# A change to a kernel

A Trainium2 kernel in raw Bass. Each change is traced through the code before it is run; then its result is given, and at the end why.

## The inputs

From the reference program:

~~~python
D_MODEL = 1024
BATCH = 1
SEQ = 512
DEPTH = 2
ATT_HEADS = 8
ATT_KV_HEADS = 2
HEAD_DIM = 64
IDX_HEADS = 8
IDX_DIM = 64
TOPK_MAX = 256
Q_BLOCK = 128
ROPE_THETA = 10000.0
RWKV_HEADS = 4
RWKV_HEAD = 64
RWKV_DECAY_LORA = 32
RWKV_A_LORA = 32
RWKV_MV_LORA = 32
RWKV_GATE_LORA = 64
RWKV_GN_EPS = 64e-5
GDN_HEADS = 4
GDN_HEAD = 64
GDN_CONV = 4
GDN_CHUNK = 64
D_FF = 2816
NORM_EPS = 1e-6
ATT_W = ATT_HEADS * HEAD_DIM
KV_W = ATT_KV_HEADS * HEAD_DIM
RWKV_W = RWKV_HEADS * RWKV_HEAD
GDN_W = GDN_HEADS * GDN_HEAD
MIX_W = ATT_W + RWKV_W + GDN_W
ATT_SPLITS = (ATT_W, KV_W, KV_W, IDX_HEADS * IDX_DIM, IDX_DIM, IDX_HEADS)
RWKV_SPLITS = (RWKV_W, RWKV_W, RWKV_W, RWKV_DECAY_LORA, RWKV_A_LORA, RWKV_GATE_LORA)
GDN_SPLITS = (GDN_W, GDN_W, GDN_W, GDN_W, GDN_HEADS, GDN_HEADS)
RWKV_IN = sum(RWKV_SPLITS)
GROUP_SPLITS = (sum(ATT_SPLITS), RWKV_IN, sum(GDN_SPLITS))
IN_W = sum(GROUP_SPLITS)
GRID_W = 64
CTX_LEN = 256
N_EVEN = (DEPTH + 1) // 2
N_ODD = DEPTH // 2
def setup_inputs(seed=0):
    out = dict(first_inputs(seed))
    for name, value in second_inputs(seed + 1).items():
        if name != "x":
            out[name + "_2"] = value
    return out
def setup_inputs(seed=0):
    import zlib
    import numpy as np
    out = dict(_drawn_inputs(seed))
    spreads = {}
    factors = {'att_q_norm': 8.0,
     'att_k_norm': 8.0,
     'rwkv_a0': 3.08,
     'rwkv_gn_w': 5.625,
     'rwkv_gn_b': 5.206,
     'rwkv_v0': 8.0,
     'rwkv_v_down': 7.233,
     'rwkv_v_up': 7.099,
     'gdn_o_norm': 4.679,
     'ctx_2': 6.401,
     'ada_b_2': 2.751,
     'norm1_g_2': 2.783,
     'norm2_g_2': 4.311,
     'q_norm_g_2': 8.0,
     'kv_norm_g_2': 8.0,
     'q_gain_2': 8.0,
     'k_gain_2': 8.0}
    for name, (base, spread) in spreads.items():
        noise = np.random.default_rng([zlib.crc32(name.encode()), seed]).standard_normal(out[name].shape)
        drawn = base * np.exp(spread * noise) if base else spread * noise
        out[name] = __import__('jax').numpy.asarray(drawn.astype(out[name].dtype))
    for name, factor in factors.items():
        out[name] = (out[name] * factor).astype(out[name].dtype)
    return out
~~~

## The kernel

This version passes the check below. Parts that the changes do not touch are left out, as marked.

~~~python
from contextlib import ExitStack
import numpy as np
import concourse.bass as bass
from concourse import mybir
P = 128
T = 512
D = 1024
KD = D // P
FF = 2816
NF = FF // P
DEPTH = 2
TB = T // P
CTX = 256
TK = T + CTX
HD = 64
QKD = 96
NORM_EPS = 1e-6
RING = 4
FFN_ORDER = (7, 4, 5, 6, 0, 1, 2, 3)
TILE = 1024
# ... lines 21 to 28 left out
PHASES = []
for _layer in range(DEPTH):
    PHASES += [(f"ffn{2 * _layer}", 66), (f"att_in{_layer}", ATT_TILES), (f"rec_in{_layer}", REC_TILES),
               (f"mix_out{_layer}", KD), (f"ffn{2 * _layer + 1}", 66)]
PHASES += [("mla_in", 18), ("mla_q", 4), ("mla_kv", 3), ("mla_out", KD), ("ffn4", 66),
           ("dft_group", 1), ("dft_time", 4), ("fourier_out", KD), ("ffn5", 66)]
BASE = {}
N_TILES = 0
for _name, _n in PHASES:
# ... lines 38 to 43 stand in the diff
PARAMS = [("ffn_g", 6 * KD), ("mix_g", 4 * KD), ("ada_b", ADA_TILES)]
for _layer in range(DEPTH):
    PARAMS += [(f"mu{_layer}", 7)] + [(f"{n}{_layer}", 2) for n in ("w0", "a0", "k_k", "k_a", "r_k", "gn_w", "gn_b")]
# ... lines 47 to 51 left out
for _name, _n in PARAMS:
# ... lines 53 to 57 left out
CONSTS = [("ident", P), ("ones", P), ("ones_head", P), ("rot", P), ("cos", T), ("sin", T), ("strict", P), ("incl", P),
          ("causal_neg", P), ("decay_neg", P), ("sel_pair", 2 * P), ("sel_head", 4 * P), ("eps", 4), ("levels", N_LEVELS * P)]
CONSTS_2 = [("rot2", P), ("cos2", T), ("sin2", T)]
CONST_AT = {}
N_CONSTS = 0
for _name, _n in CONSTS:
# ... lines 64 to 67 left out
for _name, _n in CONSTS_2:
    CONST2_AT[_name] = N_CONSTS_2
    N_CONSTS_2 += _n
EPS_NORM, EPS_L2, EPS_GN, EPS_ONE = range(4)
GN_EPS = 64e-5
L2_EPS = 1e-12
NEG = -1e30
TAKEN = -3e38
TOPK = 128
ROW_WI, ROW_B, ROW_A = 0, 32, 64
# ... lines 78 to 85 stand in the diff
        S = {}
        def sem(*names):
            for name in names:
                S[name] = ctx.enter_context(nc.semaphore(name))
# ... lines 90 to 93 left out
        w_hi = sb("w_hi", [P, RING, TILE], F32R)
# ... lines 95 to 100 left out
        rtok_room = sb("rtok", [P, TB + 1])
        rtok, unused = rtok_room[:, 0:TB], rtok_room[:, TB:TB + 1]
        head_tok = sb("head_tok", [P, 96])
        ada = sb("ada", [P, 2, ADA_TILES])
        gmod = sb("gmod", [P, 2, KD])
# ... lines 106 to 112 left out
        with nc.sbuf_tensor("w_raw", [P, RING, TILE], F32) as w_raw:
            pass
        w_lo = sb("w_lo", [P, RING, TILE], F32R)
        with nc.sbuf_tensor("core_mem", [P, 16, T], F32) as core_mem:
# ... lines 117 to 123 left out
        with ExitStack() as mla_scope:
            def rounded(name, shape):
                return mla_scope.enter_context(nc.sbuf_tensor(name, shape, F32R))
# ... lines 127 to 130 left out
        with ExitStack() as fourier_scope:
            g_hi = fourier_scope.enter_context(nc.sbuf_tensor("g_hi", [P, 16, T], F32R))
            g_lo = fourier_scope.enter_context(nc.sbuf_tensor("g_lo", [P, 16, T], F32R))
        mem = sb("mem", [P, 48, T])
        ps = ctx.enter_context(nc.psum_tensor("ps", [P, 8, T], F32))
        def const(name, lo=0, n=P):
            return consts[:, CONST_AT[name] + lo:CONST_AT[name] + lo + n]
        def param(name, c=0, n=1):
            return params[:, PARAM_AT[name] + c:PARAM_AT[name] + c + n]
# ... lines 140 to 144 left out
        def eps(which):
            return const("eps", which, 1)
# ... lines 147 to 198 left out
        INDEX_PAIRS = [(n, c) for n in (3, 2, 1) for c in range(4)]
        FIRST_INDEX_TILE = 6
        def index_pair(tile):
# ... lines 202 to 208 stand in the diff
                return h_hi, h_lo
            return a_lo[:, 6:6 + KD, :], a_lo[:, 6 + KD:6 + 2 * KD, :]
        def raw_banks(name):
            return 4, 5
# ... lines 213 to 223 stand in the diff
        def probs_unit(i):
            return core_mem[:, S_P + i, :] if i < 2 else sq[:, i - 2, :]
        N_PAIRS = len(ITEMS) // 2
# ... lines 227 to 233 left out
        ctx_sq = flat2[:, 12 * T:12 * T + KD * CTX].rearrange("p (k t) -> p k t", k=KD)
# ... lines 235 to 238 left out
        consts2 = flat2[:, 4 * T:4 * T + N_CONSTS_2]
# ... lines 240 to 244 left out
        MLA_ORDER = (0, 1, 2, 6, 7, 8, 3, 4, 5, *range(9, 18))
        LATENT_BANKS = ((0, None), (1, None), (3, None), (4, 6), (5, 7), (4, 6))
        Q_UNITS, K_UNITS, V_UNITS = 8, KB, KB
# ... lines 248 to 284 left out
        def ada_col(layer, part, k, which=0):
            q = (6 * layer + part) * KD + k
            return ada[:, which, q:q + 1]
        def ada_cols(layer, part, which=0):
            q = (6 * layer + part) * KD
            return ada[:, which, q:q + KD]
        x_loaded = [ctx.enter_context(nc.semaphore(f"x_loaded{s}")) for s in range(2)]
        w_loaded = [ctx.enter_context(nc.semaphore(f"w_loaded{s}")) for s in range(RING)]
        ada_loaded = [ctx.enter_context(nc.semaphore(f"ada_loaded{s}")) for s in range(2)]
        sem("basics_loaded", "consts_loaded", "w_hi_ready", "w_lo_ready", "w_used", "out_stored")
        sem("sq_ready", "ss_ready", "std_ready", "rtok_ready", "rstd_ready", "hf_ready", "h_hi_ready", "h_ready", "x_ready")
        sem("sq_added", "raw_hi", "raw_lo", "raw_used", "raw_scaled", "raw_evened")
        sem("silu_ready", "af_ready", "a_hi_ready", "a_ready", "down_added")
        sem("cond_loaded", "cond_ready", "ada_used")
        sem("dve_order", "act_order")
        sem("ap_ready", "conv_act_v", "gates_moved", "beta_spread", "g_spread", "dt_spread")
        sem("proj_out", "rot_ready", "roped", "head_sq", "head_sum", "head_std", "head_inv", "head_spread", "head_done")
        sem("wi_ready", "v_ready", "v_out", "index_ready", "relu_ready", "score_added", "bonus_taken")
        sem("s_ready", "max_ready", "p_ready", "p_turned", "pt_out", "pv_done", "o_taken", "ot_ready", "y_att_out")
        sem("shifted", "lora_in", "lora_ready", "gates_ready", "decay_in", "decay_ready", "kk_in", "vf_moved", "vd_ready", "vd_out",
            "vu_ready", "v_gate", "bonus_in", "bonus_sum", "rwkv_ready", "turned", "turned_out")
        sem("conv_ready", "sp_in", "sp_ln", "g_ready", "beta_ready", "g_turned", "g_taken", "spread_taken", "eg_ready", "dt_ready",
            "kd_ready", "gdn_ready")
# ... lines 308 to 317 stand in the diff
            first, last = 2 * P, CONST_AT["eps"]
            half = KD // 2
            x_t = io["x_t"].rearrange("(k p) t -> p k t", p=P)
            sp.dma_start(x[:, 0:half, :], x_t[:, 0:half, :]).then_inc(x_loaded[0], 16)
            sp.dma_start(consts[:, 0:first], io["consts"][:, 0:first]).then_inc(S["basics_loaded"], 16)
            levels, merge = CONST_AT["levels"], CONST_AT["levels"] + SMALL_LEVEL * P
            sp.dma_start(consts[:, last:levels], io["consts"][:, last:levels]).then_inc(S["basics_loaded"], 16)
            sp.dma_start(params[:, :], io["params"]).then_inc(S["basics_loaded"], 16)
            sp.dma_start(x[:, half:, :], x_t[:, half:, :]).then_inc(x_loaded[1], 16)
            for s in range(RING):
                sp.dma_start(w_raw[:, s, :], io["tiles"][s]).then_inc(w_loaded[s], 16)
            sp.dma_start(consts[:, first:last], io["consts"][:, first:last]).then_inc(S["consts_loaded"], 16)
            sp.dma_start(consts[:, levels:], io["consts"][:, merge:merge + P]).then_inc(S["consts_loaded"], 16)
            sp.dma_start(lora[:, :, :], io["lora"].rearrange("l p n -> p l n")).then_inc(S["consts_loaded"], 16)
            sp.dma_start(v_down[:, :, :], io["v_down"].rearrange("(c p) n -> p c n", p=P)).then_inc(S["consts_loaded"], 16)
# ... lines 333 to 351 stand in the diff
                sp.wait_ge(S["gates_moved"], 32 * l + 16)
                sp.wait_ge(S["bonus_sum"], l + 1)
                for h in range(4):
                    sp.dma_start(core_mem[HD * (h % 2):HD * (h % 2) + HD, R_SQ + h // 2, :], gates[0, h].partition_broadcast(HD)).then_inc(S["beta_spread"], 16)
                sp.wait_ge(S["g_ready"], l + 1)
                sp.dma_start(gates[1], soft).then_inc(S["gates_moved"], 16)
                sp.wait_ge(S["gates_moved"], 32 * l + 32)
                sp.wait_ge(S["bonus_taken"], l + 1)
                for h in range(4):
                    sp.dma_start(sil[HD * (h % 2):HD * (h % 2) + HD, h // 2, :], gates[1, h].partition_broadcast(HD)).then_inc(S["g_spread"], 16)
                sp.wait_ge(S["conv_ready"], l + 1)
                for h in range(4):
                    sp.dma_start(mem[:, 20:24, blk(2 * (h % 2) + h // 2)], gates[1, h].rearrange("(n t) -> n t", t=P).partition_broadcast(P)).then_inc(S["dt_spread"], 16)
            start = RING
            for l in range(DEPTH):
                stop = BASE[f"mix_out{l}"] + RING
                load_tiles(start, stop)
                spread_gates(l)
                start = stop
# ... lines 371 to 388 stand in the diff
            def due(name, n=1):
                seen[name] = seen.get(name, 0) + n
                return seen[name]
            def link(ins):
                ins.then_inc(S["act_order"], 1)
                act.wait_ge(S["act_order"], due("act_order"))
            def round_tile(t, i=None, step=RING):
                if i is None and t >= stream_tiles:
                    return
                turn = t // RING + 1
                act.wait_ge(w_loaded[t % RING], 16 * turn if i is None else 16 * i + 16 * turn)
                nc.scalar.activation(w_hi[:, t % RING, :], w_raw[:, t % RING, :], ACT.Copy).then_inc(S["w_hi_ready"], 1)
            def square_x(n, k, updates):
                if updates:
                    act.wait_ge(S["x_ready"], KD * (updates - 1) + n + 1)
                else:
                    act.wait_ge(x_loaded[k // (KD // 2)], 16)
                norms = seen.get("norms", 0)
                if n == 0 and norms:
                    act.wait_ge(S["ss_ready"], norms)
                if n > len(squares):
                    act.wait_ge(S["sq_added"], (KD - 2) * norms + n - len(squares))
                nc.scalar.activation(square_slot(n), x[:, k, :], ACT.Square).then_inc(S["sq_ready"], 1)
# ... lines 412 to 415 left out
            def raise_raw(name, k):
                nc.scalar.activation(raw_parts(name)[0][:, k, :], x[:, k, :], ACT.Copy, scale=raw_gain(name, k)).then_inc(S["raw_hi"], 1)
            def norm_raw(name, updates):
                order, base = raw_order(name), BASE[name]
                early, todo = seen.pop("early"), order[seen.pop("raw_early"):]
# ... lines 421 to 425 left out
                nc.scalar.activation(rtok[:, :], ps[:, 7, 0:TB], ACT.Sqrt, scale=1.0 / D, bias=eps(EPS_NORM)).then_inc(S["std_ready"], 1)
                for t in seen.pop("late_tiles"):
# ... lines 428 to 444 left out
            def norm_x(order, updates, between=None, shift=None):
                for n in range(seen.pop("early", 0), KD):
                    square_x(n, order[n], updates)
                    if not updates and 3 <= n < 5:
                        round_tile(n - 3)
                if between:
                    between()
                act.wait_ge(S["ss_ready"], due("norms"))
                nc.scalar.activation(rtok[:, :], ps[:, 7, 0:TB], ACT.Sqrt, scale=1.0 / D, bias=eps(EPS_NORM)).then_inc(S["std_ready"], 1)
                for t in seen.pop("late_tiles"):
                    round_tile(t)
                round_h(range(KD), shift)
# ... lines 457 to 465 left out
                seen["late_tiles"] = [base + KD - 1 + 4]
            def round_h(chunks, shift=None):
                for n, k in enumerate(chunks):
                    act.wait_ge(S["hf_ready"], due("hf_ready"))
                    if shift is None:
                        ins = nc.scalar.activation(h_hi[:, k, :], sil[:, n % 2, :], ACT.Copy)
                    else:
                        ins = nc.scalar.activation(h_hi[:, k, :], sil[:, n % 2, :], ACT.Identity, bias=shift(k))
                    ins.then_inc(S["h_hi_ready"], 1)
# ... lines 475 to 485 left out
            def ffn(n, order, updates, shift=None):
                name = f"ffn{n}"
                base, raw, after = BASE[name], name in RAW, RAW_NEXT.get(name)
# ... lines 489 to 541 left out
                seen["late_tiles"] = [down + NF - 2 + 4, down + NF - 1 + 4]
            act.wait_ge(S["basics_loaded"], 48)
            seen["late_tiles"] = range(2, RING)
# ... lines 545 to 733 left out
            def post(l, updates):
# ... lines 735 to 740 left out
                round_h((2, 3))
                act.wait_ge(S["head_spread"], due("head_spread"))
                head_roots(2, 2, 1.0 / HD, EPS_GN)
                round_h(range(4, KD))
                round_out(BASE[f"mix_out{l}"], updates, RAW_NEXT[f"mix_out{l}"])
            def mla(order, updates):
                base = BASE["mla_in"]
# ... lines 748 to 754 stand in the diff
                def latent(m):
                    bank, ctx_bank = LATENT_BANKS[m]
                    if m < 3:
                        nc.scalar.activation(cq_hi[:, m, :], ps[:, bank, :], ACT.Copy, scale=param("mla_qn", m))
# ... lines 759 to 778 left out
                        nc.scalar.activation(mem2[:, CTX_STD, 0:CTX], ps[:, 6, 0:CTX], ACT.Sqrt, scale=1.0 / D, bias=eps(EPS_NORM)).then_inc(S["ctx_std"], 1)
# ... lines 780 to 790 left out
                def norm_unit(u):
# ... lines 792 to 800 left out
                    bias = eps(EPS_NORM) if u < Q_UNITS else kpe_bias[:, n - TB:n - TB + 1]
# ... lines 802 to 830 left out
                scale = float(QKD ** -0.5)
# ... lines 832 to 842 left out
                round_h(range(KD))
                round_out(BASE["mla_out"], updates)
            def mla_outputs_out():
                t = due("ot") - 1
# ... lines 847 to 864 stand in the diff
                l = int(name[-1]) if name[-1].isdigit() else None
                if name.startswith("ffn"):
                    ffn(l, order, updates, (lambda k: ada_col(l - 4, 3, k)) if l >= 4 else None)
                    updates, order = updates + 1, FFN_ORDER
                if name == "ffn0":
                    act.wait_ge(S["consts_loaded"], 80)
                if name.startswith("rec_in"):
                    attention(l, order, updates)
                if name.startswith("mix_out"):
                    recurrences(l, updates)
                    updates, order = updates + 1, range(KD)
                if name == "mla_out":
                    mla(order, updates)
                    updates, order = updates + 1, range(KD)
                if name == "fourier_out":
                    fourier(order, updates)
                    updates, order = updates + 1, range(KD)
        @block.vector
        def _(dve):
            seen = {}
            def due(name, n=1):
                seen[name] = seen.get(name, 0) + n
                return seen[name]
            def link(ins):
                ins.then_inc(S["dve_order"], 1)
                dve.wait_ge(S["dve_order"], due("dve_order"))
            def split_h(chunks, make, shift=None):
                todo, before = None, seen.get("h_hi_ready", 0)
                for n, k in enumerate(list(chunks) + [None]):
                    if k is not None:
                        if n >= 2:
                            dve.wait_ge(S["h_ready"], before + n - 1)
                        make(k, sil[:, n % 2, :]).then_inc(S["hf_ready"], 1)
                    if todo is not None:
                        dve.wait_ge(S["h_hi_ready"], due("h_hi_ready"))
                        slot, hi = sil[:, (n - 1) % 2, :], h_hi[:, todo, :].bitcast(F32)
                        if shift is None:
                            ins = nc.vector.tensor_tensor(h_lo[:, todo, :], slot, hi, ALU.subtract)
                        else:
                            ins = nc.vector.scalar_tensor_tensor(h_lo[:, todo, :], slot, shift(todo), hi, ALU.add, ALU.subtract)
                        ins.then_inc(S["h_ready"], 1)
                    todo = k
# ... lines 907 to 915 left out
            def lower_raw(name, k):
                hi, lo = raw_parts(name)
                dve.wait_ge(S["raw_hi"], due("raw_hi"))
                nc.vector.scalar_tensor_tensor(lo[:, k, :], x[:, k, :], raw_gain(name, k), hi[:, k, :].bitcast(F32), ALU.mult, ALU.subtract).then_inc(S["raw_lo"], 1)
            def norm_x(gain, shift=None, raw=None):
                todo = raw_order(raw)[seen.pop("raw_early"):] if raw else ()
                for k in todo:
                    lower_raw(raw, k)
                if not seen.get("std_ready"):
                    for n in range(1, KD - 1):
                        add_square(n)
                dve.wait_ge(S["std_ready"], due("std_ready"))
                nc.vector.reciprocal(rtok[:, :], rtok[:, :]).then_inc(S["rtok_ready"], 1)
                dve.wait_ge(S["rstd_ready"], due("rstd_ready"))
                def make(k, slot):
                    return nc.vector.scalar_tensor_tensor(slot, x[:, k, :], gain(k), ps[:, 7, :], ALU.mult, ALU.mult)
                split_h(raw_order(raw) if raw else range(KD), make, shift)
                if raw:
                    link(nc.vector.tensor_copy(raw_rstd(raw), ps[:, 7, :]))
# ... lines 935 to 944 left out
            def ffn(n, gain, shift, gate):
                name = f"ffn{n}"
                base, raw, after = BASE[name], name in RAW, RAW_NEXT.get(name)
# ... lines 948 to 956 left out
                            nc.vector.tensor_tensor(sil[:, 0, :], ps[:, raw_banks(name)[0], :], raw_rstd(name), ALU.mult).then_inc(S["raw_scaled"], 1)
# ... lines 958 to 975 left out
                if n < 4:
# ... lines 977 to 979 left out
                    dve.wait_ge(S["ada_used"], lo + ADA_PER_FFN + 1)
                    for c, tiles in ((0, ADA_PER_FFN), (1, 2 * both)):
# ... lines 982 to 987 stand in the diff
                            dve.wait_ge(S["down_added"], 3 * (NF * n + (NF // 2) * (2 - half) - 1) + d + 1)
                        else:
                            dve.wait_ge(S["w_used"], base + 2 * NF + (NF // 2) * (2 - half))
                        nc.vector.scalar_tensor_tensor(x[:, k, :], ps[:, k, :], gate(k), x[:, k, :], ALU.mult, ALU.add).then_inc(S["x_ready"], 1)
# ... lines 992 to 1019 left out
            def attention(l):
# ... lines 1021 to 1025 left out
                first = seen.get("proj_out", 0)
# ... lines 1027 to 1231 left out
                V.tensor_reduce(EIGHTH, by_16(const("ident")), AX_X, ALU.add)
                V.tensor_reduce(QUARTER, const("ident").rearrange("p (q c) -> p q c", c=32), AX_X, ALU.add)
                link(V.tensor_reduce(EYE16, const("ident").rearrange("p (b c) -> p c b", c=16), AX_X, ALU.add))
# ... lines 1235 to 1386 left out
                    V.tensor_tensor(x[:, k, :], x[:, k, :], ps[:, (k - 1) % KD, :], ALU.add).then_inc(S["x_ready"], 1)
# ... lines 1388 to 1391 left out
            def modulate(layer, part, gain, which=0, slot=0):
                link(nc.vector.scalar_tensor_tensor(gmod[:, slot, :], ada_cols(layer, part + 1, which), 1.0, gain, ALU.add, ALU.mult))
# ... lines 1394 to 1396 left out
                    nc.vector.scalar_tensor_tensor(x[:, k, :], ps[:, (k - 1) % KD, :], ada_col(layer, 2, k), x[:, k, :], ALU.mult, ALU.add).then_inc(S["x_ready"], 1)
                    if k < KD - 1:
                        add_square(k)
            def mla():
# ... lines 1401 to 1404 left out
                def low_part(m):
                    bank, ctx_bank = LATENT_BANKS[m]
                    dve.wait_ge(S["lat_taken"], m + 1)
                    if m < 3:
                        ins = V.scalar_tensor_tensor(cq_lo[:, m, :], ps[:, bank, :], param("mla_qn", m), cq_hi[:, m, :].bitcast(F32), ALU.mult, ALU.subtract)
                    else:
                        for part, source in ((slice(0, T), ps[:, bank, :]), (slice(T, TK), ps[:, ctx_bank, 0:CTX])):
                            ins = V.scalar_tensor_tensor(ckv_lo[:, m - 3, part], source, param("mla_kvn", m - 3), ckv_hi[:, m - 3, part].bitcast(F32), ALU.mult, ALU.subtract)
                    ins.then_inc(S["lat_lo"], 1)
# ... lines 1414 to 1430 left out
                V.tensor_tensor(hc_lo[:, :, :], ctx_x, hc_hi[:, :, :].bitcast(F32), ALU.subtract).then_inc(S["ctx_ready"], 1)
# ... lines 1432 to 1480 left out
                for u in range(QK_UNITS):
                    h, inv, tok, source = unit_heads(u), unit_sums(u), unit_tokens(u), unit_products(u)
# ... lines 1483 to 1499 left out
                scale = float(QKD ** -0.5)
# ... lines 1501 to 1522 left out
            def mla_outputs(items):
# ... lines 1524 to 1526 left out
                link(nc.vector.reciprocal(inv, stat[:, ST_SUM + 8 * g:ST_SUM + 8 * g + 8]))
                o = lambda ap: ap.rearrange("p (h d) -> p h d", d=HD)
                dve.wait_ge(S["ot_ready"], items // 8 - 1)
# ... lines 1530 to 1542 stand in the diff
                if name.startswith("ffn") and l < 4:
                    ffn(l, lambda k: param("ffn_g", KD * l + k), None, lambda k: 0.5)
                if name == "ffn0":
                    dve.wait_ge(S["consts_loaded"], 80)
# ... lines 1547 to 1558 left out
        def _(pe):
            seen = {}
            def due(name, n=1):
                seen[name] = seen.get(name, 0) + n
                return seen[name]
            def products(bank, slot, cols, hi, lo, first, last, w_first=True):
                wh, wl = w_hi[:, slot, cols:cols + P], w_lo[:, slot, cols:cols + P]
# ... lines 1566 to 1575 left out
            def first_tiles(t, banks=(0, 1), order=range(KD)):
                pe.wait_ge(S["w_lo_ready"], t + 2)
                for n, k in enumerate(order):
                    pe.wait_ge(S["h_hi_ready"], due("h_ready"))
                    for r in range(2):
                        block, slot = slice(k * P, (k + 1) * P), (t + r) % RING
# ... lines 1582 to 1584 left out
                    for r in range(2):
                        block, slot = slice(k * P, (k + 1) * P), (t + r) % RING
# ... lines 1587 to 1589 left out
            def sum_squares():
                if not seen.pop("sum_begun", 0):
                    sum_first()
                pe.wait_ge(S["sq_ready"], KD * seen["norms"])
                for j in range(TB):
                    ins = nc.tensor.matmul(ps[:, 7, j:j + 1], square_slot(KD - 1)[:, j * P:(j + 1) * P], const("ones", 0, 1),
                                           start=False, stop=True, skip_group_check=True)
                ins.then_inc(S["ss_ready"], 1)
# ... lines 1598 to 1602 left out
            def norm_sums():
                sum_squares()
                spread_rstd()
# ... lines 1606 to 1608 left out
                    ins = nc.tensor.matmul(ps[:, 7, j * P:(j + 1) * P], rtok[:, j:j + 1].to_broadcast([P, P]), const("ident"), start=True, stop=True)
                ins.then_inc(S["rstd_ready"], 1)
            def raw_tiles(name):
# ... lines 1612 to 1616 left out
                first = seen.get("raw_chunk", 0)
# ... lines 1618 to 1637 left out
            def ffn(n):
# ... lines 1639 to 1688 left out
                    ins = nc.tensor.matmul(ps[:, bank, blk(n)], chunk[:, blk(n)], const("ident"), start=True, stop=True)
# ... lines 1690 to 1732 left out
                            ins = nc.tensor.transpose(ps[:, 7, 8 * n:8 * n + 8], mem[ROW_WI:ROW_WI + 8, U_MISC, blk(n)], const("ident")[0:8, 0:8])
# ... lines 1734 to 1750 left out
                            ins = nc.tensor.transpose(ps[:, 7, blk(n)], mem[:, U_V, blk(n)], const("ident"))
# ... lines 1752 to 1803 left out
                            ins = nc.tensor.transpose(ps[:, 0, 4 * n:4 * n + 4], soft[:, blk(n)], const("ident", ROW_A, 4)[rows, :])
# ... lines 1805 to 1833 left out
                        ins = nc.tensor.transpose(ps[:, 4 + i % 2, blk(j)], probs_unit(i % 4)[:, blk(j)], const("ident"))
# ... lines 1835 to 1869 left out
                    ins = nc.tensor.transpose(ps[:, 4, blk(c)], core_mem[:, S_OUT, blk(c)], const("ident"))
# ... lines 1871 to 1873 left out
                    ins = nc.tensor.transpose(ps[:, bank, blk(n)], src[:, blk(n)], const("ident"))
# ... lines 1875 to 1971 left out
                        ins = nc.tensor.matmul(ps[:, 6, blk(2 + c)], const("ident"), both(vb_t[c]), start=False, stop=True)
# ... lines 1973 to 2039 left out
            def out_tiles(base, order=range(KD)):
                first_tiles(base, (7, 0), order)
                for k in range(2, KD):
                    linear_tile(ps[:, k - 1, :], base + k, between=sum_first if k == KD - 1 else None)
                seen["sum_begun"] = 1
# ... lines 2045 to 2047 left out
            def mla():
# ... lines 2049 to 2051 left out
                for p, m in enumerate(MLA_ORDER):
# ... lines 2053 to 2067 left out
                    else:
                        j, part = (m - 6) // 3, (m - 6) % 3
                        if j == 0 and part < 2:
                            pe.wait_ge(S["lat_lo"], part + 1)
                        if j:
                            pe.wait_ge(S[("c_out", "u_taken", "conv_taken")[part]], j)
                        linear_tile(ps[:, part, :], t)
                    if p == 9:
                        pe.wait_ge(S["lat_lo"], 3)
                        pe.wait_ge(S["lat_added"], 1)
                        for at, chunk in enumerate([mem2[:, CQ_STD, blk(n)] for n in range(TB)] + [ckv_sq[:, 0, blk(n)] for n in range(KB)]):
                            ins = nc.tensor.matmul(ps[:, 3, at:at + 1], chunk, const("ones", 0, 1), start=True, stop=True)
                        ins.then_inc(S["lat_sum"], 1)
# ... lines 2081 to 2087 stand in the diff
                            rows += [const2(name, T)[PE_ROWS, blk(n)] for n in range(TB)]
                        for n, row in enumerate(rows):
                            nc.tensor.transpose(ps[:, 7, 32 * n:32 * n + 32], row, square)
                        for n, name in enumerate(("q_gain", "k_gain")):
                            ins = nc.tensor.matmul(ps[:, 7, 448 + 32 * n:480 + 32 * n], param(name)[PE_ROWS, :].to_broadcast([32, P]), square, start=True, stop=True)
# ... lines 2093 to 2133 left out
                            ins = nc.tensor.transpose(ps[0:QKD, 4 + slot % 4, blk(h)], unit_tokens(u)[:, 4 * x + h, :], const("ident"))
# ... lines 2135 to 2163 left out
                            ins = nc.tensor.transpose(psf[:, 4 * T + j * P:4 * T + (j + 1) * P], probs[(i - 1) % 2][:, blk(j)], const("ident"))
# ... lines 2165 to 2175 left out
                out_tiles(BASE["mla_out"])
            def mla_outputs_turn():
                pe.wait_ge(S["o_taken"], due("o_taken"))
                pe.wait_ge(S["y_att_out"], due("ot") - 1)
                for c in range(4):
# ... lines 2181 to 2219 stand in the diff
                    ffn(l)
                if name == "ffn0":
                    pe.wait_ge(S["consts_loaded"], 80)
                if name.startswith("rec_in"):
                    attention(l)
                if name.startswith("mix_out"):
# ... lines 2226 to 2237 left out
    both = np.stack([g, u], 1).reshape(2 * NF, P, TILE)
    d = down.reshape(NF // 2, 2, P, 2, 4 * P).transpose(3, 0, 2, 1, 4)[::-1].reshape(NF, P, TILE)
    return [both, d]
def _mix_in_columns():
    zero = [3280]
    run = lambda at, n: list(range(at, at + n))
# ... lines 2244 to 2253 left out
def _tile_stream(a):
# ... lines 2255 to 2263 left out
    run = lambda at, n: list(range(at, at + n))
    cols = run(0, 640) + [2208] * HD + run(640, 32) + [2208] * 32
    for j in range(4):
        for part in (1, 2, 0):
# ... lines 2268 to 2315 left out
def _consts():
# ... lines 2317 to 2332 left out
    c["eps"] = np.tile(np.array([[NORM_EPS, L2_EPS, GN_EPS, 1.0]]), (P, 1))
    first = np.concatenate([np.asarray(c[n], f32) for n, _ in CONSTS], 1)
# ... lines 2335 to 2349 left out
    consts, consts_2 = _consts()
# ... lines 2351 to 2353 left out
        "tiles": _tile_stream(a),
# ... lines 2355 to 2364 left out
    io = {n: nc.dram_tensor("in_" + n, v.shape, mybir.dt.from_np(v.dtype), kind="ExternalInput").ap() for n, v in arrays.items()}
# ... lines 2366 to 2369 left out
~~~

## The check

Each version is built for the chip and then run in the instruction-level simulator with its race detector on. The run must end, and the outputs must be finite and agree with the reference within bounds. A version can fail by a data race, a semaphore race, a deadlock, NaN or inf, wrong values, a read of memory that it has not written, or a refusal by the build. The simulator fills memory that was never written with NaN and refuses most reads of bytes that still belong to an earlier tile. The race detector takes semaphore waits and drains, with what follows from them, as order. Queue order serves between TensorE's matmuls and transposes, except in the row-tile case below; on another engine it does not order a compute instruction's write after an earlier compute instruction's read, whatever the distance. It also counts as data races, when nothing orders them, two engines on one PSUM bank and 32-partition quadrant, reads included; two matmuls from different row tiles of one tiling mode into one bank and quadrant; and two Pool instructions in which different Q7 cores both read or both write the same 16 partitions, the cores being counted from each operand's start partition. A wait on an engine's compute instruction covers its earlier compute instructions. Most reads of SBUF or PSUM bytes last written under another tensor's name are refused, padding included.

## Change 1, to the kernel above

~~~diff
--- before.py
+++ after.py
@@ -38,6 +38,10 @@
     BASE[_name] = N_TILES
     N_TILES += _n
 assert N_TILES % RING == 0
+SKIPPED = {"dft_time": 2}
+N_SLOTS = N_TILES - SKIPPED["dft_time"]
+for _name in ("fourier_out", "ffn5"):
+    BASE[_name] -= SKIPPED["dft_time"]
 ADA_TILES = DEPTH * 6 * KD
 ADA_PER_FFN = ADA_TILES // 4
 ADA_CTX = 2 * KD
@@ -78,8 +82,7 @@
 DECAY = float(np.exp(-0.5))
 def build_program(nc, io, out):
     run = [n for n, _ in PHASES]
-    last_tile = max(BASE[n] + dict(PHASES)[n] for n in run)
-    stream_tiles = -(-last_tile // RING) * RING
+    stream_tiles = N_SLOTS
     with ExitStack() as ctx:
         def sb(name, shape, dt=F32):
             return ctx.enter_context(nc.sbuf_tensor(name, shape, dt))
@@ -202,7 +205,7 @@
             p = tile - FIRST_INDEX_TILE
             return p if 0 <= p < len(INDEX_PAIRS) else None
         FROM_LAST = (KD - 1, *range(KD - 1))
-        RAW_NEXT = {"ffn0": "att_in0", "mix_out0": "ffn1", "ffn1": "ffn2", "ffn2": "att_in1", "mix_out1": "ffn3"}
+        RAW_NEXT = {"ffn0": "att_in0", "mix_out0": "ffn1", "ffn1": "ffn2", "ffn2": "att_in1", "mix_out1": "ffn3", "ffn4": "dft_group"}
         RAW = {after: name for name, after in RAW_NEXT.items()}
         def raw_parts(name):
             if RAW[name].startswith("ffn"):
@@ -213,11 +216,25 @@
         def raw_order(name):
             return FFN_ORDER if RAW[name].startswith("ffn") else tuple(range(KD))
         def raw_gain(name, k):
+            if name == "dft_group":
+                return gmod[:, 1, k:k + 1]
             n = int(name[-1])
             return param("ffn_g" if name.startswith("ffn") else "mix_g", KD * n + k)
         def raw_rstd(name):
             return mem[:, 27 if name.startswith("ffn") else 47, :]
         ATT_ORDER = (0, 3, 2, 1)
+        FOLD_PAIRS = [(g, n) for g in (2, 3, 0, 1) for n in range(2)]
+        TIME_CHUNKS = (4, 5, 6, 7, 0, 1, 2, 3)
+        TIME_BANKS = (7, 0, 2, 3, 4, 5, 6, 1)
+        SHIFT_PAIR = 2
+        def fold_banks(p):
+            return ((4, 5), (6, 1), (2, 3))[p % 3]
+        def last_pair(p):
+            return p == len(FOLD_PAIRS) - 1
+        def folds(p):
+            return [mem[:, 32 + 2 * (p % 2) + part, :] for part in range(2)]
+        FOLD_PART = mem[:, 36, :]
+        shift_sum = mem[0:KD // 2, 37, 0:2 * P]
         def out_bank(block):
             return 6 + block % 2
         ITEMS = [(n, c, hh) for n in ATT_ORDER for c in range(4) for hh in range(2)]
@@ -308,10 +325,10 @@
         sem("gram_ready", "gram_taken", "small_ready", "diagonal_ready", "diagonal_spread", "t1_ready", "t1_out", "dx_ready", "merged16", "merged32", "merged64", "a_gram_ready", "a_gram_out",
             "r_ready", "r_out", "u_ready", "u_out", "y_ready", "y_out", "s_next", "s_out")
         sem("mean_ready", "centred")
-        sem("ctx_loaded", "consts2_loaded", "ctx_sq", "ctx_sum", "ctx_std", "ctx_f", "ctx_hi", "ctx_ready", "o_factor",
+        sem("ctx_loaded", "ctx_sq", "ctx_sum", "ctx_std", "ctx_f", "ctx_hi", "ctx_ready", "o_factor",
             "ctx_added", "lat_taken", "lat_lo", "lat_added", "lat_sum", "lat_std", "lat_inv", "c_out", "u_taken", "conv_taken",
             "tables_turned", "tables_ready", "qk_ready", "qk_sq", "qk_sum", "qk_std", "qk_scaled", "qk_done", "qk_turned", "qk_out", "vtok_ready", "vtok_out",
-            "g_done", "g_hi_ready", "g_split")
+            "bank_done", "g_hi_ready", "g_split", "folded")
         block = ctx.enter_context(nc.Block())
         @block.sync
         def _(sp):
@@ -333,19 +350,20 @@
             sp.dma_start(v_up[:, :], io["v_up"]).then_inc(S["consts_loaded"], 16)
             base = BASE["mla_in"]
             reordered = [base + p for p in range(len(MLA_ORDER)) if MLA_ORDER[p] != p]
-            def load_tile(t):
+            def load_tile(t, skipped=0):
                 sp.wait_ge(S["w_used"], t + 1 - RING)
-                sp.dma_start(w_raw[:, t % RING, :], io["tiles"][base + MLA_ORDER[t - base] if t in reordered else t]).then_inc(w_loaded[t % RING], 16)
-            def load_tiles(start, stop):
+                tile = base + MLA_ORDER[t - base] if t in reordered else t + skipped
+                sp.dma_start(w_raw[:, t % RING, :], io["tiles"][tile]).then_inc(w_loaded[t % RING], 16)
+            def load_tiles(start, stop, skipped=0):
                 whole = range(-(-start // RING), stop // RING)
                 for t in range(start, RING * whole.start):
-                    load_tile(t)
+                    load_tile(t, skipped)
                 with sp.Fori(whole.start, whole.stop) as i:
                     for r in range(RING):
                         sp.wait_ge(S["w_used"], RING * i + (r + 1 - RING))
-                        sp.dma_start(w_raw[:, r, :], io["tiles"][RING * i + r]).then_inc(w_loaded[r], 16)
+                        sp.dma_start(w_raw[:, r, :], io["tiles"][RING * i + (r + skipped)]).then_inc(w_loaded[r], 16)
                 for t in range(RING * whole.stop, stop):
-                    load_tile(t)
+                    load_tile(t, skipped)
             def spread_gates(l):
                 sp.wait_ge(S["beta_ready"], l + 1)
                 sp.dma_start(gates[0], mem[ROW_B:ROW_B + 4, U_MISC, :]).then_inc(S["gates_moved"], 16)
@@ -371,18 +389,25 @@
             load_tiles(start, reordered[0])
             for t in reordered:
                 load_tile(t)
-            load_tiles(reordered[-1] + 1, stream_tiles)
+            sines = BASE["dft_time"] + 1
+            load_tiles(reordered[-1] + 1, sines)
+            load_tile(sines, 1)
+            load_tiles(sines + 1, stream_tiles, SKIPPED["dft_time"])
             sp.wait_ge(S["x_ready"], KD * sum(n.startswith("ffn") or n.endswith("_out") or "mix_out" in n for n in run))
             sp.dma_start(out.rearrange("(k p) t -> p k t", p=P), x[:, :, :]).then_inc(S["out_stored"], 16)
             sp.wait_ge(S["vf_moved"], 16)
             sp.wait_ge(S["out_stored"], 16)
         @block.gpsimd
         def _(pool):
+            def low_part(s, count):
+                pool.wait_ge(S["w_hi_ready"], count)
+                nc.gpsimd.tensor_tensor(w_lo[:, s, :], w_raw[:, s, :], w_hi[:, s, :].bitcast(F32),
+                                        ALU.subtract).then_inc(S["w_lo_ready"], 1)
             with pool.Fori(0, stream_tiles // RING) as i:
                 for s in range(RING):
-                    pool.wait_ge(S["w_hi_ready"], RING * i + (s + 1))
-                    nc.gpsimd.tensor_tensor(w_lo[:, s, :], w_raw[:, s, :], w_hi[:, s, :].bitcast(F32),
-                                            ALU.subtract).then_inc(S["w_lo_ready"], 1)
+                    low_part(s, RING * i + (s + 1))
+            for t in range(stream_tiles // RING * RING, stream_tiles):
+                low_part(t % RING, t + 1)
         @block.scalar
         def _(act):
             seen = {}
@@ -748,7 +773,7 @@
                 def load_ctx():
                     act.wait_ge(S["x_ready"], KD * updates)
                     act.dma_start(ctx_x, io["ctx_t"].rearrange("(k p) t -> p k t", p=P)).then_inc(S["ctx_loaded"], 16)
-                    act.dma_start(consts2, io["consts_2"]).then_inc(S["consts2_loaded"], 16)
+                    act.dma_start(consts2, io["consts_2"]).then_inc(S["consts_loaded"], 16)
                 norm_x(order, updates, load_ctx, lambda k: ada_col(0, 0, k))
                 act.wait_ge(S["ctx_loaded"], 16)
                 nc.scalar.activation(ctx_sq, ctx_x, ACT.Square).then_inc(S["ctx_sq"], 1)
@@ -847,18 +872,33 @@
                 act.wait_ge(S["ot_ready"], t + 1)
                 nc.scalar.activation(mem2[:, Y_MLA:Y_MLA + 4, blk(t % TB)], heads(ps[:, 7, :]), ACT.Copy).then_inc(S["y_att_out"], 1)
             def fourier(order, updates):
-                norm_x(order, updates, shift=lambda k: ada_col(1, 0, k))
                 t = BASE["dft_group"]
-                for i in range(16):
-                    if i < 15:
-                        act.wait_ge(S["g_done"], i + 1)
+                seen.pop("raw_early")
+                for n in range(seen.pop("early"), KD):
+                    square_x(n, order[n], updates)
+                for k in order[KD // 2:]:
+                    raise_raw("dft_group", k)
+                act.wait_ge(S["ss_ready"], due("norms"))
+                nc.scalar.activation(rtok[:, :], ps[:, 7, 0:TB], ACT.Sqrt, scale=1.0 / D, bias=eps(EPS_NORM)).then_inc(S["std_ready"], 1)
+                late = list(seen.pop("late_tiles"))
+                act.wait_ge(S["rtok_ready"], seen["norms"])
+                for p, (g, n) in enumerate(FOLD_PAIRS):
+                    if last_pair(p):
+                        act.wait_ge(S["w_used"], t + 1)
                     else:
-                        act.wait_ge(S["w_used"], t + 1)
-                    nc.scalar.activation(g_hi[:, i, :], ps[:, i % 4, :], ACT.Copy).then_inc(S["g_hi_ready"], 1)
+                        act.wait_ge(S["bank_done"], p + 1)
+                    nc.scalar.activation(FOLD_PART, ps[:, fold_banks(p)[0], :], ACT.Copy, scale=rtok[:, n:n + 1]).then_inc(S["raw_scaled"], 1)
+                    for part, source in enumerate(folds(p)):
+                        act.wait_ge(S["folded"], 2 * p + part + 1)
+                        nc.scalar.activation(g_hi[:, 4 * g + 2 * part + n, :], source, ACT.Copy).then_inc(S["g_hi_ready"], 1)
+                    if p in (1, 3):
+                        round_tile(late.pop(0))
+                    if p == SHIFT_PAIR:
+                        nc.scalar.activation(shift_sum, ps[0:KD // 2, 0, 0:2 * P], ACT.Copy, scale=float(T / np.sqrt(T * 256)))
                 round_tile(t + 4)
-                for m in range(4):
-                    round_tile(BASE["dft_time"] + m + 4)
-                round_h(FROM_LAST)
+                round_h(TIME_CHUNKS)
+                for u in range(5, 7):
+                    round_tile(t + u)
                 round_out(BASE["fourier_out"], updates)
             updates, order = 0, range(KD)
             for name in run:
@@ -982,6 +1022,8 @@
                         if tiles:
                             ins = nc.vector.tensor_tensor(ada[:, c, lo:lo + tiles], ada[:, c, lo:lo + tiles], param("ada_b", lo, tiles), ALU.add)
                     link(ins)
+                if after == "dft_group":
+                    modulate(1, 0, param("mix_g", 3 * KD, KD), slot=1)
                 for half in (1, 0):
                     for d, k in enumerate(FFN_ORDER[4 - 4 * half:8 - 4 * half]):
                         if d < 3:
@@ -1530,13 +1572,33 @@
                 nc.vector.tensor_tensor(o(mem2[:, O_MLA, :]), o(ps[:, 6, :]), inv.unsqueeze(2).to_broadcast([P, 8, HD]), ALU.mult).then_inc(S["o_taken"], 1)
             def fourier():
                 V = nc.vector
-                modulate(1, 0, param("mix_g", 3 * KD, KD))
-                norm_x(lambda k: gmod[:, 0, k:k + 1], lambda k: ada_col(1, 0, k))
-                for i in range(16):
-                    dve.wait_ge(S["g_hi_ready"], i + 1)
-                    V.tensor_tensor(g_lo[:, i, :], ps[:, i % 4, :], g_hi[:, i, :].bitcast(F32), ALU.subtract).then_inc(S["g_split"], 1)
-                dve.wait_ge(S["w_used"], BASE["dft_time"] + 4)
-                split_h(FROM_LAST, lambda k, slot: V.tensor_copy(slot, ps[:, k, :]))
+                t, negative = BASE["dft_group"], head_tok[:, 0:TB]
+                seen.pop("raw_early")
+                for k in FFN_ORDER[KD // 2:]:
+                    lower_raw("dft_group", k)
+                dve.wait_ge(S["std_ready"], due("std_ready"))
+                V.reciprocal(rtok[:, :], rtok[:, :]).then_inc(S["rtok_ready"], 1)
+                dve.wait_ge(S["rtok_ready"], seen["std_ready"])
+                link(V.tensor_scalar(negative, rtok[:, :], -1.0, None, ALU.mult))
+                for p, (g, n) in enumerate(FOLD_PAIRS):
+                    far = ps[:, fold_banks(p)[1], :]
+                    dve.wait_ge(S["raw_scaled"], sum(name.startswith("ffn") for name in RAW) + p + 1)
+                    if p >= 2:
+                        dve.wait_ge(S["g_split"], 2 * p - 2)
+                    V.scalar_tensor_tensor(folds(p)[0], far, rtok[:, n + 2:n + 3], FOLD_PART, ALU.mult, ALU.add).then_inc(S["folded"], 1)
+                    V.scalar_tensor_tensor(folds(p)[1], far, negative[:, n + 2:n + 3], FOLD_PART, ALU.mult, ALU.add).then_inc(S["folded"], 1)
+                    for part, source in enumerate(folds(p)):
+                        u = 4 * g + 2 * part + n
+                        dve.wait_ge(S["g_hi_ready"], 2 * p + part + 1)
+                        V.tensor_tensor(g_lo[:, u, :], source, g_hi[:, u, :].bitcast(F32), ALU.subtract).then_inc(S["g_split"], 1)
+                def in_time(c, slot):
+                    j = TIME_CHUNKS.index(c)
+                    if j < KD - 1:
+                        dve.wait_ge(S["bank_done"], len(FOLD_PAIRS) + j)
+                    else:
+                        dve.wait_ge(S["w_used"], t + 3)
+                    return V.tensor_copy(slot.rearrange("p (u two) -> p two u", two=2), ps[:, TIME_BANKS[j], :].rearrange("p (two u) -> p two u", two=2))
+                split_h(TIME_CHUNKS, in_time)
                 add_gated(BASE["fourier_out"], 1)
             for name in run:
                 l = int(name[-1]) if name[-1].isdigit() else None
@@ -2081,7 +2143,7 @@
                     if p == 10:
                         pe.wait_ge(S["lat_taken"], 6)
                         pe.wait_ge(S["lat_lo"], 5)
-                        pe.wait_ge(S["consts2_loaded"], 16)
+                        pe.wait_ge(S["consts_loaded"], 80 + 16)
                         square = const("ident")[PE_ROWS, PE_ROWS]
                         rows = [kpe[PE_ROWS, blk(n)] for n in range(KB)]
                         for name in ("cos2", "sin2"):
@@ -2181,39 +2243,69 @@
                     ins = nc.tensor.transpose(ps[:, 7, blk(c)], mem2[:, O_MLA, blk(c)], const("ident"))
                 ins.then_inc(S["ot_ready"], 1)
             def fourier():
-                norm_sums()
+                updated = KD * [n for n in run if n.startswith("ffn") or n.endswith("_out") or "mix_out" in n].index("ffn4")
                 t = BASE["dft_group"]
+                first = seen.get("raw_chunk", 0)
+                due("raw_chunk", KD)
+                pe.wait_ge(S["x_ready"], updated + 3)
                 pe.wait_ge(S["w_lo_ready"], t + 1)
-                for i in range(16):
-                    g, n = i // 4, i % 4
-                    if n == 0:
-                        pe.wait_ge(S["h_ready"], due("h_ready", 2))
-                    if i >= 4:
-                        pe.wait_ge(S["g_split"], i - 3)
+                table = lambda w, k: w[:, t % RING, k * T:(k + 1) * T]
+                def group_unit(g, n, bank):
                     for k in range(2):
-                        wh, wl = (w[:, t % RING, k * T:(k + 1) * T] for w in (w_hi, w_lo))
+                        wh, wl = table(w_hi, k), table(w_lo, k)
                         lh, ll = (a[:, 2 * g + k, blk(n)] for a in (h_hi, h_lo))
-                        nc.tensor.matmul(ps[:, i % 4, :], lh, wh, start=(k == 0), stop=False)
-                        nc.tensor.matmul(ps[:, i % 4, :], lh, wl, start=False, stop=False)
-                        ins = nc.tensor.matmul(ps[:, i % 4, :], ll, wh, start=False, stop=(k == 1))
-                    ins.then_inc(S["w_used"] if i == 15 else S["g_done"], 1)
-                pe.wait_ge(S["g_split"], 16)
-                for m in range(4):
-                    t = BASE["dft_time"] + m
-                    pe.wait_ge(S["w_lo_ready"], t + 1)
-                    for tc in range(2):
-                        n = 2 * (m % 2) + tc
-                        wh, wl = (w[:, t % RING, tc * T:(tc + 1) * T] for w in (w_hi, w_lo))
-                        for c in range(KD):
-                            at = slice((m // 2) * 2 * P + (c % 2) * P, (m // 2) * 2 * P + (c % 2) * P + P)
-                            lh, ll = (a[:, 4 * (c // 2) + n, at] for a in (g_hi, g_lo))
-                            start, stop = m == 0 and tc == 0, m == 3 and tc == 1
-                            nc.tensor.matmul(ps[:, c, :], lh, wh, start=start, stop=False, skip_group_check=True)
-                            nc.tensor.matmul(ps[:, c, :], lh, wl, start=False, stop=False, skip_group_check=True)
-                            ins = nc.tensor.matmul(ps[:, c, :], ll, wh, start=False, stop=stop, skip_group_check=True)
-                    ins.then_inc(S["w_used"], 1)
+                        nc.tensor.matmul(ps[:, bank, :], lh, wh, start=(k == 0), stop=False)
+                        nc.tensor.matmul(ps[:, bank, :], lh, wl, start=False, stop=False)
+                        ins = nc.tensor.matmul(ps[:, bank, :], ll, wh, start=False, stop=(k == 1))
+                    return ins
+                def shift_products():
+                    for k in range(2):
+                        for w in (w_hi, w_lo):
+                            nc.tensor.matmul(ps[0:KD // 2, 0, 0:2 * P], ada_cols(1, 0)[:, k::2], table(w, k)[:, 0:2 * P].bitcast(F32),
+                                                   start=(k == 0 and w is w_hi), stop=(k == 1 and w is w_lo))
+                for p, (g, n) in enumerate(FOLD_PAIRS):
+                    chunks_in = {0: 4, 4: 6, 6: 8}
+                    if p in chunks_in:
+                        pe.wait_ge(S["raw_hi"], first + chunks_in[p])
+                        pe.wait_ge(S["raw_lo"], first + chunks_in[p])
+                    if p in (1, 2):
+                        pe.wait_ge(S["x_ready"], updated + (6, 8)[p - 1])
+                    if p >= 3:
+                        pe.wait_ge(S["folded"], 2 * (p - 3) + 2)
+                    if p == SHIFT_PAIR:
+                        shift_products()
+                    group_unit(g, n, fold_banks(p)[0])
+                    group_unit(g, n + 2, fold_banks(p)[1]).then_inc(S["w_used" if last_pair(p) else "bank_done"], 1)
+                    if p == 0:
+                        sum_squares()
+                        due("rtok_ready")
+                cosines = BASE["dft_time"]
+                pe.wait_ge(S["w_lo_ready"], cosines + 2)
+                for j, c in enumerate(TIME_CHUNKS):
+                    g, bank = c // 2, TIME_BANKS[j]
+                    pe.wait_ge(S["g_split"], max(4 * (j // 2) + 4, 2 * SHIFT_PAIR + 4))
+                    if j in (2, 4, 6):
+                        pe.wait_ge(S["folded"], 10 + j)
+                    for part in range(2):
+                        out = ps[:, bank, 2 * P * part:2 * P * part + 2 * P]
+                        for n in range(2):
+                            unit = 4 * g + 2 * part + n
+                            for s, slot in enumerate((cosines, cosines + 1)):
+                                at = slice(2 * P * s + P * (c % 2), 2 * P * s + P * (c % 2) + P)
+                                wh, wl = (w[:, slot % RING, n * T + part:(n + 1) * T:2] for w in (w_hi, w_lo))
+                                lh, ll = (a[:, unit, at] for a in (g_hi, g_lo))
+                                last = n == 1 and s == 1
+                                nc.tensor.matmul(out, lh, wh, start=(n == 0 and s == 0), stop=False, skip_group_check=True)
+                                ins = nc.tensor.matmul(out, lh, wl, start=False, stop=False, skip_group_check=True)
+                                if j == KD - 1 and part == 1 and last:
+                                    ins.then_inc(S["w_used"], 1)
+                                if part == 0 and n == 0 and s == 0:
+                                    nc.tensor.matmul(out[:, 0:1], shift_sum[:, P * (c % 2):P * (c % 2) + P], const("ident")[0:KD // 2, g:g + 1],
+                                                     start=False, stop=False, skip_group_check=True)
+                                ins = nc.tensor.matmul(out, ll, wh, start=False, stop=last, skip_group_check=True)
+                    ins.then_inc(S["bank_done" if j < KD - 1 else "w_used"], 1)
                 pe.wait_ge(S["h_ready"], seen["h_ready"] + 2)
-                out_tiles(BASE["fourier_out"], FROM_LAST)
+                out_tiles(BASE["fourier_out"], TIME_CHUNKS)
             for name in run:
                 l = int(name[-1]) if name[-1].isdigit() else None
                 if name.startswith("ffn"):
~~~

### Trace

1. The hunks in order.
- Constants: `SKIPPED`, `N_SLOTS = N_TILES - 2`; `BASE` of fourier_out and ffn5 drops by 2; `stream_tiles = N_SLOTS`.
- `RAW_NEXT` gains `"ffn4": "dft_group"`; `raw_gain` returns `gmod[:, 1, k:k+1]` for it.
- New names: `FOLD_PAIRS`, `TIME_CHUNKS`, `TIME_BANKS`, `fold_banks`, mem rows 32 to 37.
- Semaphores: consts2_loaded and g_done leave; bank_done and folded arrive.
- SP: `load_tile`/`load_tiles` take `skipped`. Pool: a tail of two tiles.
- ACT: consts2 DMA increments consts_loaded; `fourier` rewritten.
- DVE: `modulate(..., slot=1)` in ffn; `fourier` rewritten.
- PE: wait of 96 on consts_loaded; `fourier` rewritten with folding, a shift product, half-width time sums.

2. Tile stream. Let t = BASE["dft_group"]. Slots are t group, t+1 cosine, t+2 sine, t+3 fourier_out. `load_tile(sines, 1)` with sines = t+2 reads DRAM tile t+3, the old m=2. The old code took the half of `g_hi` and `g_lo` by `(m // 2) * 2 * P`, so m=2 is the second table for token blocks 0 and 1. Slot t+3 with skipped 2 reads t+5, the old fourier_out base. N_TILES is a multiple of 4, so the loop's last dynamic index is 4(N/4-2)+3+2 = N-3 and the static tail reads N-2 and N-1. All are in bounds.

3. Pool tail. Does a Fori over `stream_tiles // RING` lose two tiles? `range(stream_tiles // RING * RING, stream_tiles)` covers slots 0 and 1 with counts t+1. It closes.

4. Rounding. ffn leaves late_tiles `[down + NF - 2 + 4, down + NF - 1 + 4]` = t+2, t+3. `fourier` rounds them at p=1 and p=3, t+4 after the pairs, t+5 and t+6 after `round_h`. The old code reached old base+3 before `round_out`; the new base t+3 plus 3 is t+6. Tile t+4 needs w_used t+1, which the last pair gives. t+5 needs t+2 and t+6 needs t+3, both given by PE at j=7. `first_tiles` needs w_lo_ready t+5, so tile t+4, rounded before `round_h`. No cycle.

5. Two w_used increments at j=7, part 1. The first sits on the last `lh, wl` matmul, with one `ll, wh` matmul of the sine slot to follow. It frees only the cosine slot, whose last use (s=0, n=1) is earlier. The Trainium skill states that matmuls complete in program order, so this release is sound; the second increment frees the sine slot.

6. consts_loaded. SP posts five DMAs, 80. ACT waited for 80 at ffn0 before its own DMA, so 96 can only mean all six. PE's earlier wait of 80 cannot be met by a partial mixture either. Closed.

7. raw_scaled now has DVE and ACT as incrementers. RAW keys starting with ffn are ffn1, ffn2, ffn3: 3, so DVE waits 4 at p=0 and 11 at p=7. The printed DVE increment is one line in the raw ffn; its surrounding loop is left out. ACT reaches its own increments only behind x_ready from later DVE work, so the two groups are ordered.

8. Raw input. `updated` counts ffn0, mix_out0, ffn1, ffn2, mix_out1, ffn3, mla_out: 56. DVE writes gmod slot 1 with `link` before the x updates, and ACT's squares wait on x_ready before `raise_raw`. In order 7,4,5,6,0,1,2,3, group 2 needs 4 raw chunks (p=0), group 3 is in those 4 (p=2), group 0 needs 6 (p=4), group 1 needs 8 (p=6): this equals `chunks_in`. The four chunks from inside ffn4 depend on left-out lines; the `KD // 2` slices on ACT and DVE agree with each other.

9. PE fold pairs. p=0 banks 4,5 after x_ready 56+3 (7,4,5 read). p=1 banks 6,1 after 56+6. p=2 banks 2,3 and shift in bank 0 after 56+8. p=3 returns to 4,5 after folded 2; p=7 to 6,1 after folded 10. Each folded follows raw_scaled, so ACT's near-bank read is covered too. ACT reads the near bank and DVE the far one, so no collision. `sum_squares` touches bank 7, free since x_ready 57.

10. Could `sum_squares` after p=0 hang? It needs eight squares, thus eight x updates, whose down matmuls PE has already issued. DVE's pending `lower_raw` needs `raise_raw`, which ACT issues after the squares. No loop back to PE is printed.

11. Fold buffers. At p=0 ACT writes mem row 36, DVE writes rows 32, 33, ACT rounds each after folded 1, 2, DVE subtracts after g_hi_ready 1, 2. p=1 rewrites row 36 after folded 2, when both readers are done. p=2 rewrites rows 32, 33 after g_split 2; p=7 waits g_split 12, the end of p=5. DVE's read of its own fold passes through folded, ACT, g_hi_ready, so it is not bare queue order. `negative` is linked; rtok is read after rtok_ready on both engines. g_hi and g_lo take 32 rows and mem is allocated after their scope closes, so rows 32 onward appear chosen to lie beyond them; all six rows are written as mem before being read.

12. Bytes of ffn4's activations under g_hi or mem: ACT's first write follows bank_done 1, a PE matmul behind all down matmuls. Closed.

13. Shift. `ada_cols(1, 0)[:, k::2]` picks chunk 2g+k for column g; K=128, output four partitions of bank 0. ACT copies it at p=2 after bank_done 3, which lies behind the shift matmuls. PE reads shift_sum from j=0 after g_split at least 8, meaning g_hi of p=3, issued after that copy. Bank 0 is rewritten at j=1, behind the same wait. Operands are fp32 on both sides, K=4 at partition 0 on both. Its constant belongs only to frequency 0, column 0 of part 0, after the start matmul set the bits. The scale T/sqrt(T*256) fits if the time tables hold the whole normalisation; those lines are left out.

14. Algebra. Blocks n and n+2 are 256 tokens apart of 512, so the tables differ by (-1)^f: sums serve even f, differences odd f. Unit 4g+2·part+n meets columns `n*T+part` step 2, 256 values into half a bank. `in_time` interleaves the halves back. Scaling rows by rtok[:, n] is legal since tokens lie on partitions. The second start in a bank clears bits of a finished half only.

15. Time banks 7,0,2,3,4,5,6,1. j=2 waits folded 12 (p=5, banks 2,3), j=4 folded 14 (p=6, banks 4,5), j=6 folded 16 (p=7, banks 6,1). g_split 8,8,12,16 cover groups 2,3,0,1. bank_done is 7 after the pairs; j=0 makes 8 and DVE waits 8+j; j=7 uses w_used t+3. Bank 7 had been read by Sqrt before any fold.

16. Output. PE waits h_ready +2 before banks 7 and 0, read at j=0, 1. Bank 1 is written after all h_hi, hence after j=7's copy. Chunk order is TIME_CHUNKS on all three engines, and the removed h_ready and rstd_ready counts vanish on both sides.

17. Nothing printed fails. The riskiest new access is PE's reuse of fold banks and bank 0 by the time sums, closed by `pe.wait_ge(S["folded"], 10 + j)` and the `2 * SHIFT_PAIR + 4` floor. Residual risk is in left-out lines: early raw count, raw_scaled count, table scaling. A pass is forecast.

Verdict before the run: it passes the check (chance of passing: 79 in 100).

### Result

The version passed the check. It also gave the right result on a Trainium2 chip.

## Why change 1 passed

A near version failed with a data race:

~~~text
PsumBankConflict: PSUM bank conflict (core 0): PE WRITE(ps) and the earlier Activation READ(ps) both use PSUM bank 2, partitions 0-31, and nothing orders them: the earlier instruction is Activation instruction #1672 and engine PE is only synchronized with Activation instructions through #1669.
Prior Instruction I-3186 : ACT Activation wait:S[bank_done]>=6 out=[dt.float32@mem_set+18432:[[24576, 128], [1, 512]]] in=[dt.float32@ps_set+1024:[[4096, 128], [1, 512]], 0, dt.float32@rtok_set+1:[[5, 128], [1, 1]], 0] func=ActivationFunctionType.Copy  update:S[raw_scaled]++1
[cut]
~~~

From that version to this one:

~~~diff
--- before.py
+++ after.py
@@ -2285,4 +2285,6 @@
                     g, bank = c // 2, TIME_BANKS[j]
                     pe.wait_ge(S["g_split"], max(4 * (j // 2) + 4, 2 * SHIFT_PAIR + 4))
+                    if j in (2, 4, 6):
+                        pe.wait_ge(S["folded"], 10 + j)
                     for part in range(2):
                         out = ps[:, bank, 2 * P * part:2 * P * part + 2 * P]
~~~

The easiest place to break was reuse of the fold banks by the time sums. At j=2, `TIME_BANKS` gives bank 2, which pair p=5 used as its near bank; `g_split` there waits for `max(4 * (j // 2) + 4, 2 * SHIFT_PAIR + 4)` = 8, the end of p=3. The fold loop's own last wait, at p=7, is `folded` 10, the end of p=4. Neither covers p=5.

The near version's message shows that gap: I-3186 waits `bank_done>=6`, reads `ps_set+1024` (bank 2), scales by `rtok_set+1` and writes `mem_set+18432` (row 36), so it is p=5's `FOLD_PART` copy. PE's write of bank 2 is likely the first time matmul of j=2.

`pe.wait_ge(S["folded"], 10 + j)` asks for 12 there. Both p=5 folds then finished, after ACT's `raw_scaled`, so bank 2 (ACT) and bank 3 (DVE) are free. At j=4 the value 14 covers p=6 on banks 4 and 5, where `g_split` 12 stops at p=5. At j=6, `g_split` 16 already covers p=7.

The deciding rule, in the check and the PSUM skill page, is that two engines' accesses to one bank and quadrant need an order; the page says the hardware does not arbitrate.

The trace in hindsight. The forecast was right. One count in step 8 is too high: group 2 reads chunks 4 and 5, which are in after 3 raw chunks of the order 7,4,5,6; the wait of 4 at p=0 is what group 3 needs. Step 15 decided it: it paired j=2, 4 and 6 with `folded` 12, 14 and 16 and with p=5, 6 and 7, and step 17 named that reuse as the riskiest access. It did not say that the wait at j=6 repeats what `g_split` 16 gives. The pass settles, for the simulator, the doubts resting on left-out lines: the early raw count in step 8, the `raw_scaled` loop in step 7 and the table scaling in step 13. The correct result on the chip supports the scaling and the values there too.

To carry over. When a change reuses PSUM banks that other engines are still evacuating, list for each bank its last reader and check that the writer's wait count reaches that reader; a wait for the operands of the new product may stop several pairs short.
